# A change to a kernel

A Trainium2 kernel in Tile. Each change is traced through the code before it is run; then its result is given, and at the end why.

## The inputs

From the reference program:

~~~python
D_MODEL = 1024
BATCH = 1
SEQ = 2048
DEPTH = 1
DEC_BATCH = 1
DEC_SEQ = 2048
PAST_LEN = 128
HEAD_DIM = 64
N_HEADS = 8
N_KV_HEADS = 2
Q_PER_KV = N_HEADS // N_KV_HEADS
ATTN_WIDTH = N_HEADS * HEAD_DIM
KV_WIDTH = N_KV_HEADS * HEAD_DIM
N_FGROUPS = 8
FGROUP_DIM = 64
F_WIDTH = N_FGROUPS * FGROUP_DIM
MIX_WIDTH = ATTN_WIDTH + F_WIDTH
IN_WIDTH = ATTN_WIDTH + 2 * KV_WIDTH + ATTN_WIDTH + F_WIDTH + F_WIDTH
PLE_DIM = 256
GRID_W = 64
Q_BLOCK = 128
ROPE_THETA = 10000.0
EPS = 1e-6
kernel_name = "hybrid_gqa_fnet_encoder"
_drawn_inputs = setup_inputs
def setup_inputs(seed: int = 0) -> dict:
    key = jax.random.key(seed)
    ks = jax.random.split(key, 16)
    f32 = jnp.float32
    nrm = lambda k, shape, s: jax.random.normal(k, shape, f32) * s
    return {
        "x_prompt": nrm(ks[0], (BATCH, SEQ, D_MODEL), 1.0),
        "x_sample": nrm(ks[1], (DEC_BATCH, DEC_SEQ, D_MODEL), 1.0),
        "p_prompt": nrm(ks[2], (DEPTH, BATCH, SEQ, PLE_DIM), 1.0),
        "p_sample": nrm(ks[3], (DEPTH, DEC_BATCH, DEC_SEQ, PLE_DIM), 1.0),
        "g_norm": 1.0 + nrm(ks[4], (DEPTH, D_MODEL), 0.02),
        "w_in": nrm(ks[5], (DEPTH, D_MODEL, IN_WIDTH), D_MODEL ** -0.5),
        "g_q": 1.0 + nrm(ks[6], (DEPTH, HEAD_DIM), 0.02),
        "g_k": 1.0 + nrm(ks[7], (DEPTH, HEAD_DIM), 0.02),
        "w_fmix": nrm(ks[8], (DEPTH, N_FGROUPS, FGROUP_DIM, FGROUP_DIM), FGROUP_DIM ** -0.5),
        "w_out": nrm(ks[9], (DEPTH, MIX_WIDTH, D_MODEL), MIX_WIDTH ** -0.5),
        "g_ple": 1.0 + nrm(ks[10], (DEPTH, D_MODEL), 0.02),
        "w_ple_gate": nrm(ks[11], (DEPTH, D_MODEL, D_MODEL), D_MODEL ** -0.5),
        "w_ple": nrm(ks[12], (DEPTH, PLE_DIM, D_MODEL), PLE_DIM ** -0.5),
        "g_final": 1.0 + nrm(ks[13], (D_MODEL,), 0.02),
    }
def setup_inputs(seed=0):
    import zlib
    import numpy as np
    out = dict(_drawn_inputs(seed))
    spreads = {}
    factors = {'g_norm': 7.738,
     'g_q': 8.0,
     'g_k': 8.0,
     'g_ple': 64.0,
     'g_final': 7.503,
     'p_prompt': 2.987,
     'p_sample': 2.979,
     'w_ple_gate': 4.461,
     'w_ple': 2.982}
    for name, (base, spread) in spreads.items():
        noise = np.random.default_rng([zlib.crc32(name.encode()), seed]).standard_normal(out[name].shape)
        drawn = base * np.exp(spread * noise) if base else spread * noise
        out[name] = __import__('jax').numpy.asarray(drawn.astype(out[name].dtype))
    for name, factor in factors.items():
        out[name] = (out[name] * factor).astype(out[name].dtype)
    return out
~~~

## The kernel

This version passes the check below. Parts that the changes do not touch are left out, as marked.

~~~python
import math
from contextlib import ExitStack
import numpy as np
import concourse.bass as bass
import concourse.tile as tile
import concourse.bass_isa as bass_isa
from concourse import mybir
F32 = mybir.dt.float32
F16 = mybir.dt.float16
I32 = mybir.dt.int32
AF = mybir.ActivationFunctionType
ALU = mybir.AluOpType
AX = mybir.AxisListType
PSUM = bass.MemoryType.PSUM
SEQ = 2048
DM = 1024
NT = 16
HD = 64
EPS = 1e-6
U_SC = 2.0 ** 8
W_EXP = 14
QK_EXP = 9
# ... lines 23 to 29 stand in the diff
NW = 16
AH = 2
FP = 2
RATE = 1.15
# ... lines 34 to 39 stand in the diff
_E = mybir.EngineType
ALL = {_E.PE, _E.Activation, _E.DVE, _E.Pool, _E.SP}
SPLIT3 = ((0, 0), (0, 1), (1, 0))
def token_order():
    p = np.arange(64)
    order = np.zeros((NT, 128), int)
    order[0, :64] = 16 * p
    order[8, :64] = 16 * p + 8
    for t in (0, 8):
        order[t, 64:] = (SEQ - order[t, :64]) % SEQ
    order[0, 64] = SEQ // 2
    p = np.arange(128)
    for t in range(1, 8):
        order[t] = 16 * (p // 16 + 8 * (p % 16)) + t
        order[t + 8] = SEQ - order[t]
    return order
def shape_constants():
    f = np.float32
    order = token_order()
    inv = (f(10000.0) ** (-np.arange(16, dtype=f) / f(16))).astype(f)
    row = np.repeat(np.arange(32, dtype=f), 64)
    col = np.tile(np.arange(64, dtype=f), 32)
    ar, ac = row[:, None] * inv, col[:, None] * inv
    ang = np.concatenate([ar, ar, ac, ac], -1).astype(np.float64)
    rope = np.concatenate([np.cos(ang), np.sin(ang)], -1).astype(f)
    rope = rope[order]
    groups = [[0, 16, 32, 48], [8, 24, 40, 56]]
    for t in range(1, 8):
        groups += [[t + 16 * i for i in range(4)], [16 - t + 16 * i for i in range(4)]]
    c1 = np.zeros((3, 128, 128))
    for v, t in enumerate((0, 8, 1)):
        r = (order[t] - t) // 16
        for g, ms in enumerate(groups):
            for i, m in enumerate(ms):
                a = 2 * np.pi * ((r * m) % 128) / 128
                c1[v, :, 8 * g + 2 * i] = np.cos(a)
                c1[v, :, 8 * g + 2 * i + 1] = np.cos(np.pi * r) if m == 0 else -np.sin(a)
    def spectrum(g, tok):
        re, im = np.zeros(128), np.zeros(128)
        m = tok % 128
        conj = m > 64
        mm = 128 - m if conj else m
        i, slot = (0, 1) if mm == 64 else (groups[g].index(mm), 0)
        for t in range(NT):
# ... lines 84 to 87 left out
            re[(2 * i + slot) * 16 + t], im[(2 * i + slot) * 16 + t] = w.real, w.imag
            if mm not in (0, 64):
# ... lines 90 to 116 left out
class Build:
    def __init__(self, ctx, tc, a, y):
# ... lines 119 to 123 left out
        self.st = ep(tc.tile_pool(name="st", bufs=2))
        self.psF = ep(tc.tile_pool(name="psF", bufs=1, space=PSUM))
        self.psG = ep(tc.tile_pool(name="psG", bufs=2, space=PSUM))
        self.grouped, self.last_stores = False, nc.sync
        self.psX, self.nx = None, 0
        self.dq, self.d1, self.nflush, self.bg = None, [], 0, iter(())
        self.slow, self.passed, self.step = [], set(), 0
# ... lines 131 to 134 left out
        self.qTd = [d(f"qTd{s}", (NT, 128, 8, 128), F16) for s in range(2)]
        self.kTd = [d(f"kTd{s}", (2, 128, NT // 2, 3, 128), F16) for s in range(2)]
        self.vd = [d(f"vd{s}", (2, 128, NT, 64), F32) for s in range(2)]
        self.gd = [d(f"gd{s}", (128, NT, 512), F32) for s in range(2)]
        self.gfd = [d(f"gfd{s}", (NT, 128, 512), F32) for s in range(2)]
        self.fod = [d(f"fod{s}", (NT, 128, 512), F32) for s in range(2)]
# ... lines 141 to 143 left out
    def bank(self):
        self.nx += 1
        if self.grouped:
            p, n = (self.psF, "ps_f") if self.psX is None else (self.psG, "ps_g")
        elif self.psX is not None and self.nx % 8 < 5:
            p, n = self.psX, "ps_x"
        else:
            p, n = (self.psF, "ps_f") if self.nx % (8 if self.psX is not None else 3) % 5 == 2 else (self.psG, "ps_g")
        return p.tile([128, 512], F32, name=n)
    def group_bank(self):
        p, n = (self.psX, "ps_x") if self.psX is not None else (self.psG, "ps_g")
        return p.tile([128, 512], F32, name=n)
    def defer(self, fn, first=False):
        if self.dq is None:
            fn()
            return [-1]
        tk = [None]
        def go():
            fn()
            tk[0] = self.nflush
        (self.d1 if first else self.dq).append(go)
        return tk
    def defer_slow(self, fn):
        if self.dq is None:
            fn()
            return [-1]
        tk = [None]
        def go():
            fn()
            tk[0] = self.nflush - 1
        self.slow.append(go)
        return tk
# ... lines 176 to 182 left out
    def flush(self):
        self.flush1()
        q, self.dq = self.dq, []
# ... lines 186 to 188 left out
    def after(self, ticket, more=0):
        while self.dq is not None and (ticket[0] is None or self.nflush <= ticket[0] + more):
            yield None
    def keep(self, name, shape, dt=F32):
        return self.const.tile(shape, dt, name=name, tag=name)
    def rsqrt(self, x, n, u="", e=None, st=None):
# ... lines 195 to 201 left out
        for it in range(3):
# ... lines 203 to 207 left out
            if e is self.nc.vector:
# ... lines 209 to 216 left out
    def pow2(self, name, m, exp):
        nc, st = self.nc, self.st
        mm = st.tile([128, 1], F32, name="p2_mm")
        nc.gpsimd.partition_all_reduce(mm[:], m, 128, bass_isa.ReduceOp.max)
        return self.pow2_all(name, mm, exp)
    def pow2_all(self, name, mm, exp):
        nc, st = self.nc, self.st
        p = st.tile([128, 1], F32, name="p2_p")
        nc.vector.tensor_scalar(out=p[:], in0=mm[:], scalar1=1e-30, scalar2=None, op0=ALU.max)
# ... lines 226 to 241 left out
    def weights(self, blocks, stage, ahead):
# ... lines 243 to 252 left out
        for b, (name, src, cols, g, dest) in enumerate(blocks):
# ... lines 254 to 258 left out
            if g is not None:
# ... lines 260 to 264 left out
            mm = st.tile([128, 1], F32, name="p2_mm")
            nc.gpsimd.partition_all_reduce(mm[:], m1[:], 128, bass_isa.ReduceOp.max)
            yield 0.0
            s, i = self.pow2_all("w_" + name, mm, W_EXP)
            self.sc[name] = i
            if g is not None:
# ... lines 271 to 274 left out
            for k in range(8):
                w = sl.pop(8 * b + k)
                f = gs[:, k:k + 1] if g is not None else s[:]
# ... lines 278 to 283 left out
    def weight_far(self, name, src, cols, g, pool):
# ... lines 285 to 294 left out
        for k in range(nk):
            load(k + ahead)
            self.defer(lambda w=sl.pop(k), k=k: nc.vector.tensor_reduce(
# ... lines 298 to 300 left out
        def scale():
            m = mx
            if g is not None:
# ... lines 304 to 309 left out
            if g is not None:
# ... lines 311 to 313 left out
        self.defer(scale)
# ... lines 315 to 317 left out
        for k in range(nk):
# ... lines 319 to 322 left out
            def low(k=k, w=w, o=o):
# ... lines 324 to 326 left out
            self.defer(low)
            yield
    def embed_rows(self, pool):
        nc, st = self.nc, self.st
        src = [self.a[n].rearrange("a o (t r) d -> r (a o t) d", t=NT) for n in ("p_prompt", "p_sample")]
        self.ptd = nc.dram_tensor("ptd", (2 * NT, 128, 4, 128), F16, kind="Internal").ap()
        self.pb = self.keep("pb", [128, 2 * NT])
        tl = {}
        def load(i):
            if i < NT:
                tl[i] = pool.tile([128, 2, 256], F32, name="p_in", tag="w2k", bufs=self.nw2k)
                j = 2 * i % NT
                nc.sync.dma_start(tl[i][:], src[2 * i // NT][:, j:j + 2, :])
# ... lines 340 to 343 left out
        for i in range(NT):
# ... lines 345 to 368 left out
    def mm(self, ps, lhs, rhs, n=512, ks=8):
        i = 0
        for k in range(ks):
            for ia, ib in SPLIT3:
                self.nc.tensor.matmul(ps, lhs(ia, k), rhs(ib, k), start=(i == 0), stop=(i == 3 * ks - 1))
                i += 1
            if k + 1 < ks:
                yield 3 * n / 2400
        yield 3 * n / 2400
# ... lines 378 to 398 left out
    def setup2(self, tmp):
        nc, a, st = self.nc, self.a, self.st
        self.gqk = []
        for n in ("g_q", "g_k"):
# ... lines 403 to 414 left out
            self.gqk.append(t)
    def channel_map(self, pool):
# ... lines 417 to 425 left out
        for v in range(2):
            ps = self.bank()
# ... lines 428 to 457 left out
    def scales3(self):
        for n in ("pg0", "pg1"):
            self.sc["h_" + n] = self.scaled("h_" + n, self.sc[n][:], 0.5 / U_SC)
        for n in ("wp0", "wp1"):
            h = self.scaled("h_" + n, self.sc[n][:], 0.5 * 2.0 ** -W_EXP)
            self.sc["p_" + n] = self.keep("p_" + n, [128, 2 * NT])
            self.nc.vector.tensor_scalar(out=self.sc["p_" + n][:], in0=self.pb[:], scalar1=h[:], scalar2=None,
                                         op0=ALU.mult)
    def xrow(self, s, t):
        v = self.a["x_prompt" if s == 0 else "x_sample"]
        return v.rearrange("o (t r) d -> t (o r) d", t=NT)[t]
    def project(self, P, PU, W, early, wkv, wq, wga, bg, mid):
        nc, st = self.nc, self.st
        CH, NC = 2, NT // 2
        order = [0] * NC + [1] * NC
        steps = [(s, order[:i].count(s)) for i, s in enumerate(order)]
# ... lines 474 to 477 left out
        ok = lambda j: j is not None and 0 <= j < n
# ... lines 479 to 487 left out
        def load_x(i, tt):
# ... lines 489 to 491 left out
                X.setdefault(i, []).append(x)
# ... lines 493 to 501 left out
        def newton(iq, iu, sq):
            ms = P.tile([128, 11 * CH], F32, name="n_ms", bufs=2)
            q, u = ms[:, :10 * CH].rearrange("p (t h) -> p t h", t=CH), ms[:, 10 * CH:]
            if sq is not None:
# ... lines 506 to 512 left out
            if iu is not None:
# ... lines 514 to 518 left out
            if iu is not None:
                R[iu] = r[:, 10 * CH:]
            if sq is not None:
# ... lines 522 to 527 left out
        def hi_u(i):
            HL[i] = []
            for tt in range(CH):
                hl = PU.tile([128, 2, DM], F16, name="hl", bufs=2)
                nc.scalar.activation(hl[:, 0, :], X[i][tt][:], AF.Copy, scale=R[i][:, tt:tt + 1])
                HL[i].append(hl)
# ... lines 534 to 544 left out
        def mm_q(i, tt):
            PQ[i, tt] = self.bank()
            uc = U[i]
            self.drain(self.mm(PQ[i, tt][:], lambda b, k: uc[:, tt, b, k, :], lambda b, k: W["q"][:, b, k, :]))
        def mm_kv(i, tt):
            PK[i, tt] = self.bank()
            uc = U[i]
            self.drain(self.mm(PK[i, tt][:, :256], lambda b, k: uc[:, tt, b, k, :], lambda b, k: W["kv"][:, b, k, :],
                               256))
        def mm_tile(i, tt):
# ... lines 555 to 567 left out
            def late():
                nc.vector.tensor_reduce(out=self.vmax[s][:, t:t + 1], in_=pkv[:, 128:256], op=ALU.max, axis=AX.X,
                                        apply_absolute_value=True)
                stores_next.append(lambda: nc.sync.dma_start(
# ... lines 572 to 604 left out
        def hi_q(i):
# ... lines 606 to 609 left out
            for b, x in enumerate((t1[:, :, 8:10, :], KD[i][:])):
                nc.scalar.activation(ks[:, :, b].rearrange("p v t d -> p t v d"), x, AF.Copy)
            QS[i] = qs, ks
        def lo_q(i):
# ... lines 614 to 624 left out
            for tt in range(CH):
# ... lines 626 to 628 left out
                stores_next.append(lambda t=t, qT=qT: self.last_stores.dma_start(self.qTd[s][t], qT[:]))
# ... lines 630 to 632 left out
            stores_next.append(lambda: self.last_stores.dma_start(self.kTd[s][:, :, c].rearrange("v p y r -> p v y r"), kT[:]))
        def sweep_part(us):
            while us > 0 and sweeps:
                try:
                    us -= next(sweeps[0])
                    if done:
                        done.append(True)
# ... lines 640 to 646 left out
        def append(i):
            sweeps.append(self.sweep_chunk(*steps[i], U.pop(i), P, self.WF))
        def make_u(i, iq=None):
            sq = square_z(iq) if iq is not None else None
# ... lines 651 to 654 left out
            if iq is not None:
# ... lines 656 to 659 left out
        def iteration(i):
            nonlocal stores, stores_next
# ... lines 662 to 696 left out
            if ok(i):
                mm_tile(i, 1)
                append(i)
# ... lines 700 to 751 left out
        append(0)
# ... lines 753 to 762 left out
        done.append(True)
# ... lines 764 to 770 left out
        append(1)
# ... lines 772 to 776 left out
    def sweep_f(self, s, c, uc, pool, W):
# ... lines 778 to 781 left out
        def first(tt):
            t = c * CH + tt
            pf = self.bank()
# ... lines 785 to 789 left out
        for tt in range(CH):
            ps = self.bank()
            yield from self.mm(ps[:], lambda b, k: uc[:, tt, b, k, :], lambda b, k: W["f"][:, b, k, :])
            F[tt] = w2k("ft")
            nc.scalar.activation(F[tt][:], ps[:], AF.Copy, scale=self.sc["inv_f"][:])
        for tt in range(CH):
            t = c * CH + tt
            ps = self.bank()
            yield from self.mm(ps[:], lambda b, k: uc[:, tt, b, k, :], lambda b, k: W["gf"][:, b, k, :])
# ... lines 799 to 802 left out
    def sweep_ga(self, s, c, uc, pool, W):
# ... lines 804 to 807 left out
        for r in range(4):
            ps = self.bank()
            yield from self.mm(ps[:, :n], lambda b, k: W["ga"][:, b, k, r * 128:(r + 1) * 128],
                               lambda b, k: uc[:, :, b, k, :], n)
            gt = w2k("gat")
            def more(r=r, gt=gt):
                nc.vector.tensor_reduce(out=self.tmax[s][:, c * 4 + r:c * 4 + r + 1], in_=gt[:, :n], op=ALU.max,
                                        axis=AX.X, apply_absolute_value=True)
                nc.gpsimd.dma_start(self.agd[s][1, r * 128:(r + 1) * 128, c * n:(c + 1) * n], gt[:, :n])
            self.silu2(gt[:, :n], ps[:, :n], self.sc["h_ga"], w2k("th"), more)
    def silu2(self, out, z, half, th, then):
# ... lines 819 to 821 left out
        self.defer(lambda: nc.vector.scalar_tensor_tensor(out=out, in0=th[:, :n], scalar=1.0, in1=z,
                                                          op0=ALU.add, op1=ALU.mult), True)
        self.defer(then)
    def fourier2(self, pool, hook):
# ... lines 826 to 835 left out
        C, G, GF, todo = {}, {}, {}, []
# ... lines 837 to 846 left out
        def loads(t):
            if t < 16:
                todo.extend([lambda: load_c(t), lambda: load_g(t, 0), lambda: load_g(t, 1)])
            if 0 <= t - 1 < 16:
                todo.extend([lambda: load_gf(t - 1, 0), lambda: load_gf(t - 1, 1)])
        def step():
            for _ in range(-(-len(todo) // 4) if len(todo) > 4 else 1):
                if todo:
                    todo.pop(0)()
        def mix(t, fT, fx):
            fo = [w2k("fo") for _ in range(2)]
            for y in (1, 0):
                ps = self.bank()
                for r in range(4):
                    o = ps[:, r * 128:(r + 1) * 128]
                    x = fx if y else None
                    nc.tensor.matmul(o, fT[:, r, y, :], self.bd[:, y, r, :], start=True, stop=x is None)
                    if x is not None:
                        nc.tensor.matmul(o, x[:, r, :], self.bd[:, 0, r, :], start=False, stop=True)
                if y:
                    nc.scalar.activation(fo[1][:], ps[:], AF.Copy)
                    step()
# ... lines 869 to 880 left out
            self.defer(both, True)
            self.tick = self.defer(lambda: self.defer(lambda: self.defer(lambda: self.defer(fin))))
            step()
            yield 0.86
        cx = pool.tile([128, 128], F32, name="c2x", bufs=1)
        for t in range(FP):
            loads(t)
            while todo:
                todo.pop(0)()
# ... lines 890 to 895 left out
        for t in range(16):
            if t == 10:
                yield from self.after(half, 3)
# ... lines 899 to 903 left out
            for i in range(2):
                ps = self.bank()
# ... lines 906 to 911 left out
                step()
                yield 0.86
                u = next(prev, None)
                if u is not None:
                    yield u
            if t % 8 == 0:
# ... lines 918 to 920 left out
                ps = self.bank()
# ... lines 922 to 929 left out
        yield from self.after(self.tick, 3)
    def unit_order(self):
        units = []
        for s in range(2):
            a, b = [[(s, kv, t) for t in range(NT)] for kv in range(2)]
            head, tail = (a[:LAG], []) if s else ([], b[NT - LAG:])
            a, b = a[len(head):], b[:NT - len(tail)]
            mix = sorted([((i + 0.5) / len(a), 0, x) for i, x in enumerate(a)] +
                         [((i + 0.5) / len(b) + 1e-3, 1, x) for i, x in enumerate(b)])
            units += head + [x for _, _, x in mix] + tail
        return units
    def attention(self, kvp):
# ... lines 942 to 944 left out
        last = {units[u][:2]: u for u in range(n)}
# ... lines 946 to 956 left out
        def load_q(u):
# ... lines 958 to 961 left out
            for b, q in enumerate((q1, q2)):
# ... lines 963 to 965 left out
        def scores(u, j):
# ... lines 967 to 969 left out
            todo = [] if j else [(kone, MR.pop(u))]
            todo += [(k[:, j % 4, y], Q[u][b]) for y, b in ((1, 0), (1, 1), (2, 0))]
            if j == 0:
                S[u] = [self.psS.tile([128, 512], F32, name="ps_s") for e in range(2)]
            for i, (w, q) in enumerate(todo):
                for e in range(2):
                    sl = slice(64 * e, 64 * e + 64)
                    nc.tensor.matmul(S[u][e][:], w[sl], q[sl].rearrange("p h q -> p (h q)"), start=j == i == 0,
                                     stop=i + 1 == len(todo), skip_group_check=True)
# ... lines 979 to 983 left out
            elif j > 1:
                nc.gpsimd.tensor_tensor(out=ACC[u][:], in0=ACC[u][:], in1=p[:], op=ALU.add)
            if j == 7:
                nc.gpsimd.tensor_tensor(out=ACC[u][:, 0, :], in0=ACC[u][:, 0, :], in1=ACC[u][:, 1, :], op=ALU.add)
                del Q[u], S[u]
                if u == last[s, kv]:
                    for b in range(2):
                        del kt[s, kv, b]
        def maxima(u, k, first=False):
            s, kv, t = units[u]
            h, half = k // 2, k % 2
            if first:
                ps = [self.psX.tile([128, 512], F32, name="ps_x")[:] for _ in range(2)]
# ... lines 997 to 1008 left out
            for c, x in enumerate(ps if first else [pm[:]]):
# ... lines 1010 to 1020 left out
        def max_rows(u, ps):
            nc.tensor.matmul(ps, nm[:], self.ident[:], start=True, stop=True)
            MR[u] = mr = kvp.tile([128, 4, 128], F16, name="mr", bufs=1)
            nc.vector.tensor_tensor(out=mr[:], in0=ps.unsqueeze(1).to_broadcast([128, 4, 128]),
                                    in1=own[:].unsqueeze(2).to_broadcast([128, 4, 128]), op=ALU.mult)
        def pv(u, j0):
# ... lines 1027 to 1036 left out
            if j0 + PVG == 8:
                if u == last[s, kv]:
# ... lines 1039 to 1041 left out
        def gather(u):
            o = O.pop(u)
            tb = pool.tile([128, 2, 128], F32, name="tb", bufs=1)
            at = pool.tile([128, 2, 128], F32, name="at", bufs=2)
# ... lines 1046 to 1055 left out
            self.defer(lambda: self.defer(add))
        def sums(u, ps):
            acc = ACC.pop(u)
            av = acc[:, 0, :].rearrange("p (c e q) -> p e c q", e=2, q=128)
            for e in range(2):
                nc.tensor.matmul(ps[64 * e:64 * e + 64], self.ones[:], av[:, e], start=True, stop=True)
        def divide(u, r):
            s, kv, t = units[u]
            at = AT.pop(u)
            x = at[:].rearrange("p c q -> p (c q)")
            nc.vector.reciprocal(r, r)
            nc.vector.tensor_tensor(out=x, in0=x, in1=r, op=ALU.mult)
            def store():
                nc.sync.dma_start(self.agd[s][0, kv * 256:(kv + 1) * 256, t * 128:(t + 1) * 128].rearrange(
                    "(c p) q -> p c q", p=128), at[:])
                self.passed.add((s, kv, t))
            self.defer(store)
        for kv in range(2):
            load_kv(0, kv)
            load_q(kv)
        nm = kvp.tile([128, 128], F32, name="nm", bufs=1)
        nc.gpsimd.memset(nm[:], 0.0)
        kone = kvp.tile([128, 128], F16, name="kone", bufs=1)
        nc.gpsimd.memset(kone[:], K_ONE)
        own = kvp.tile([128, 4], F32, name="own", bufs=1)
        nc.gpsimd.tensor_tensor(out=own[:], in0=self.ident[:, 0:4], in1=self.ident[:, 64:68], op=ALU.add)
        def lead(g):
            v, k = divmod(g + AHEAD, 8)
            if v < n:
                yield from maxima(v, k, g < 0)
            if k == 1 and 0 <= v - 1 < n:
                negate(v - 1)
        def leads():
            for g in range(-AHEAD, 0):
                yield from lead(g)
                yield
                if g == -2:
                    max_rows(0, self.bank()[:, 0:128])
        self.ahead = leads()
        pool = yield 0.0
        self.ones = pool.tile([128, 64], F32, name="ones", bufs=1)
        nc.gpsimd.memset(self.ones[:], 1.0)
        fresh = {last[0, kv]: kv for kv in range(2)}
        for g in range(8 * n + 7):
            self.step = g
            self.flush()
            u, j = g // 8, g % 8
            if j == 0 and 0 <= u and u + 2 < n:
                load_q(u + 2)
            if j == 4 and u - 1 in fresh:
                load_kv(1, fresh[u - 1])
# ... lines 1107 to 1124 stand in the diff
        nc.vector.tensor_reduce(out=m[:, 0:1], in_=self.tmax[s][:], op=ALU.max, axis=AX.X)
        nc.vector.tensor_reduce(out=m[:, 1:2], in_=self.vmax[s][:], op=ALU.max, axis=AX.X)
        nc.vector.tensor_reduce(out=m[:, 2:3], in_=self.fmax[s][:], op=ALU.max, axis=AX.X)
    def mix_scale(self, s, mm):
        nc, st = self.nc, self.st
        b = st.tile([128, 1], F32, name="mxb")
        nc.vector.tensor_scalar(out=b[:], in0=mm[:, 0:1], scalar1=mm[:, 1:2], scalar2=self.sc["a_bound"][:],
                                op0=ALU.mult, op1=ALU.mult)
        nc.vector.tensor_tensor(out=b[:], in0=b[:], in1=mm[:, 2:3], op=ALU.max)
        sc, inv = self.pow2_all(f"mix{s}", b, W_EXP)
        iv = [self.mul1(f"mixo{s}{n}", inv[:], self.sc[f"wo{n}"][:]) for n in range(2)]
        return sc, iv
    def mix(self, s, out):
        nc, st = self.nc, self.st
        m = self.small.tile([128, 64], F32, name="mx4", bufs=1)
        nc.gpsimd.memset(m[:], 0.0)
        yield from self.after(self.defer(lambda: self.mix_max(s, m)))
        ps = self.bank()
        nc.tensor.matmul(ps[0:64, 0:128], m[:], self.ident[:], start=True, stop=True)
        r, mm = [st.tile([128, 4], F32, name=f"mx4{b}", bufs=1) for b in "rs"]
        nc.vector.memset(r[:], 0.0)
        nc.vector.tensor_reduce(out=r[0:64, 0:1], in_=ps[0:64, 0:128], op=ALU.max, axis=AX.X)
        nc.vector.tensor_scalar(out=m[:], in0=self.ident[:, 0:64], scalar1=r[:, 0:1], scalar2=None, op0=ALU.mult)
        yield from self.after([self.nflush])
        ps = self.bank()
        for e in range(2):
            nc.tensor.matmul(ps[64 * e:64 * e + 64, 0:64], self.ones[:], m[:], start=True, stop=True)
        nc.vector.tensor_copy(mm[:, 0:3], ps[:, 0:3])
        yield None
        yield from self.after(self.defer(lambda: out.append(self.mix_scale(s, mm))))
    def outp(self, pool0, ow, open_pool):
        nc, st = self.nc, self.st
        N2 = 2 * NT
        yv = [self.y[s].rearrange("o (t r) d -> t (o r) d", t=NT) for s in range(2)]
        X, M, PT, HT, IN, TK, TM = ({} for _ in range(7))
        ok = lambda t: 0 <= t < N2
        def load(t):
            ag = pool0.tile([128, 3, 4, 128], F32, name="ag", bufs=1)
            IN[t] = ag
            d = self.agd[t // NT].rearrange("a (k p) c -> a p k c", p=128)[:, :, :, t % NT * 128:(t % NT + 1) * 128]
            return [
                lambda: nc.sync.dma_start(ag[:, 0], d[0]),
                lambda: nc.sync.dma_start(ag[:, 2], d[1]),
                lambda: nc.sync.dma_start(ag[:, 1].rearrange("p k q -> p (k q)"), self.fod[t // NT][t % NT]),
                *[lambda: None] * PAD,
                lambda: TM.update({t: self.defer(lambda: nc.gpsimd.tensor_tensor(
                    out=ag[:, 0], in0=ag[:, 0], in1=ag[:, 2], op=ALU.mult))}),
            ]
        def load_x(t):
            X[t] = pool.tile([128, DM], F32, name="h", bufs=4)
            nc.sync.dma_start(X[t][:], self.xrow(t // NT, t % NT))
        def split(t):
            ag = IN.pop(t)[:, 0:2].rearrange("p a k q -> p (a k) q")
            msc = mix[t // NT][0]
            mh = pool0.tile([128, 2, 8, 128], F16, name="mh", bufs=MB)
            fT = pool0.tile([128, 2, 4, 128], F16, name="mT", bufs=MB)
            M[t] = mh, fT
            nc.scalar.activation(mh[:, 0], ag, AF.Copy, scale=msc[:])
            turn = lambda b: nc.sync.dma_start_transpose(fT[:, b], mh[:, b, 4:8, :].rearrange("p k q -> p (k q)"))
            turn(0)
            def low():
                nc.vector.scalar_tensor_tensor(out=mh[:, 1], in0=ag, scalar=msc[:], in1=mh[:, 0],
                                               op0=ALU.mult, op1=ALU.subtract)
                turn(1)
            return self.defer_slow(low)
        def load_p(t):
            PT[t] = pool.tile([128, 4, 128], F16, name="pT", bufs=2)
            nc.sync.dma_start(PT[t][:], self.ptd[t])
        def out1(t, n):
            mh, fT = M[t]
            def fin(ps):
                x = X[t]
                nc.vector.scalar_tensor_tensor(
                    out=x[:, n * 512:(n + 1) * 512], in0=ps[:], scalar=mix[t // NT][1][n][:],
                    in1=x[:, n * 512:(n + 1) * 512], op0=ALU.mult, op1=ALU.add)
            return (lambda b, k: mh[:, b, k, :] if k < 4 else fT[:, b, k - 4, :],
                    lambda b, k: ow[f"wo{n}"][b][:, k, :], fin)
        def out3(t, n):
            hT = HT[t]
            def fin(ps):
                sl = slice(n * 512, (n + 1) * 512)
# ... lines 1206 to 1212 stand in the diff
                    def last():
                        nc.vector.scalar_tensor_tensor(out=pp[:], in0=th[:], scalar=1.0, in1=pp[:], op0=ALU.add,
# ... lines 1215 to 1243 stand in the diff
                for ia, ib in SPLIT3:
                    for g, sl, a, z in ((up, slice(0, 64), i == 0, False), (low, slice(64, 128), False, i == 23)):
                        if g is not None:
                            nc.tensor.matmul(g[0][:], g[1](ia, k)[sl], g[2](ib, k)[sl], start=a, stop=z,
                                             skip_group_check=True)
                    i += 1
# ... lines 1250 to 1261 stand in the diff
            if u == 0:
                sq = pool.tile([128, 2, DM], F16, name="h_hl", bufs=1)[:, 0, :]
            else:
                sq = pool.tile([128, DM], F16, name="sq", bufs=1)[:]
            nc.scalar.activation(sq, X[t][:], AF.Square, accum_out=ss[:, u:u + 1])
        def norm(ss):
            ms = st.tile([128, 2], F32, name="h_ms")
            e = nc.vector if self.dq is None else nc.gpsimd
            e.tensor_scalar(out=ms[:], in0=ss[:], scalar1=1.0 / DM, scalar2=EPS, op0=ALU.mult, op1=ALU.add)
            r = self.rsqrt(ms[:], 2, "h", e)
            q = st.tile([128, 1], F32, name="h_r")
            e.tensor_scalar(out=q[:], in0=r[:, 0:1], scalar1=U_SC, scalar2=None, op0=ALU.mult)
            return q, r
        def out4(t, r):
            x = X.pop(t)
            def fin():
                last = t == N2 - 1
                for i in range(1 + last):
                    sl = slice(512 * i, 512 * i + 512 if last else DM)
                    nc.vector.scalar_tensor_tensor(out=x[:, sl], in0=x[:, sl], scalar=r[:, 1:2], in1=gfin[:, sl],
                                                   op0=ALU.mult, op1=ALU.mult)
                    (nc.sync if last else nc.gpsimd).dma_start(yv[t // NT][t % NT][:, sl], x[:, sl])
            return self.defer_slow(fin)
        def out2(t, q):
            hl = pool.tile([128, 2, DM], F16, name="h_hl", bufs=1)
            HT[t] = hT = pool.tile([128, 2, 8, 128], F16, name="hT", bufs=2)
            x = X[t]
            nc.scalar.activation(hl[:, 0, :], x[:], AF.Copy, scale=q[:])
            nc.sync.dma_start_transpose(hT[:, 0, :, :], hl[:, 0, :])
            def fin():
                nc.vector.scalar_tensor_tensor(out=hl[:, 1, :], in0=x[:], scalar=q[:], in1=hl[:, 0, :],
                                               op0=ALU.mult, op1=ALU.subtract)
                nc.sync.dma_start_transpose(hT[:, 1, :, :], hl[:, 1, :])
            return self.defer_slow(fin)
        def ready(t):
            while not self.passed.issuperset((t // NT, kv, t % NT) for kv in range(2)):
                yield None
        def prep(t):
            yield from ready(t)
            for f in load(t) + (list(later) if t == 1 else []):
                f()
                yield None
            if t == NT // 2:
                yield from self.mix(1, mix)
            yield from self.after(TM.pop(t), 1)
            while MB == 1 and t - 1 in M:
                yield None
            tm.append(split(t))
        def along(g, pr):
            for us in g:
                for _ in range(round(us / 0.648) if us else 0):
                    next(pr, None)
                poll()
                yield us
        def poll():
            while due and (self.dq is None or self.nflush >= due[0][0]):
                due.pop(0)[1]()
        def wait(d, t):
            while t not in d:
                yield None
                poll()
            yield from self.after(d.pop(t))
        def middle(t):
            ss = st.tile([128, 2], F32, name="h_ss")
# ... lines 1326 to 1331 stand in the diff
                HT.pop(t - 2)
            if ok(t):
                square(t, 0, ss)
            q, r = norm(ss)
            def late():
                if ok(t):
                    tk[t] = out2(t, q)
                if ok(t - 2):
                    t4[t - 2] = out4(t - 2, r)
            due.append((self.nflush + 4, late))
            if self.dq is None:
                poll()
        mix = []
        yield from self.mix(0, mix)
        yield from ready(0)
        first = load(0)
        for f in first[:-1]:
            f()
        yield from self.after([self.nflush], 3)
        first[-1]()
        yield from self.after(TM.pop(0), 2)
        yield from self.after(split(0), 1)
        yield "go"
# ... lines 1355 to 1380 stand in the diff
                load_x(t + 1)
                yield from pr
                yield from self.after(tm.pop())
    def drain(self, g):
        for _ in g:
            pass
    def interleave(self, att, fill, total, steps):
        budget, done, n, live = 0.0, 0.0, float(steps), True
        self.dq = []
        for share in att:
            if n > 0:
                budget += max(total - done - budget, 0.0) / n * share
                n -= share
            budget = min(budget, CAP)
            while budget > 0 and live:
                try:
                    us = next(fill)
                except StopIteration:
                    live = False
                    break
                if us is None:
                    break
                budget -= us
                done += us
        self.flush()
        self.flush()
        self.run_slow(99)
        self.dq = None
    def run(self):
        nc, tc, a = self.nc, self.tc, self.a
        w_in = a["w_in"][0]
        cols = dict(q=(0, 512), kv=(512, 768), ga=(768, 1280), f=(1280, 1792), gf=(1792, 2304))
        pool = lambda n, b=1, **k: tc.tile_pool(name=n, bufs=b, reuse_waits="tile", **k)
        w_stack = ExitStack()
        with pool("psA", 5, space=PSUM) as self.psX, pool("A", side="right") as A:
            with pool("A1", side="right") as A1:
                u_stack = ExitStack()
                AU = u_stack.enter_context(pool("AU", side="right"))
                def early():
                    u_stack.close()
# ... lines 1421 to 1427 left out
                manual = tc.manual_schedule(engines=ALL)
# ... lines 1429 to 1432 left out
                held = {}
                def places(tags, m):
                    def stage(k, cols):
                        if k % m == 0:
                            tag, n = tags[k // m]
                            held[tag, k // m] = A1.tile([128, m, cols], F32, name="w_" + tag, tag=tag, bufs=n)
                        t = held[tags[k // m][0], k // m]
                        if k % m == m - 1:
                            del held[tags[k // m][0], k // m]
# ... lines 1442 to 1477 left out
        self.psX = None
# ... lines 1479 to 1481 left out
        self.psS = att_stack.enter_context(pool("psS", 2, space=PSUM))
        self.psM = att_stack.enter_context(pool("psM", 1, space=PSUM))
        self.psO = att_stack.enter_context(pool("psO", 1, space=PSUM))
        fill_stack = ExitStack()
        def att():
            yield self.atts.send(AP)
            yield from self.atts
        def fill():
            self.nw2k = NW
            self.small = C0 = fill_stack.enter_context(pool("C0", side="right"))
            with pool("B", side="right") as B:
                self.bd = B.tile([128, 2, 4, 128], F32, name="bd")
                ow = {}
                def wload(n, k, pool):
                    if k == 0:
                        w = pool.tile([128, 2, 8, 512], F16, name="w_" + n, tag="w16")
                        ow[n] = [w[:, b] for b in range(2)]
                    for b in range(2):
                        nc.sync.dma_start(ow[n][b][:, 2 * k:2 * k + 2, :], self.wd[n][:, b, 2 * k:2 * k + 2, :])
                wl = [lambda n=n, k=k, p=p: wload(n, k, p)
                      for n, p in (("wo0", WP), ("wo1", WP), ("pg0", WP1), ("pg1", WP)) for k in range(4)]
                self.WF.clear()
                calls = []
                def hook(n=1):
                    calls.append(n)
                    for _ in range(n if n > 1 else len(calls) % 2):
                        if wl:
                            wl.pop(0)()
                out, go = iter(()), None
                for us in self.fourier2(B, hook):
                    if us == "half":
                        out = self.outp(C0, ow, lambda: fill_stack.enter_context(pool("C", side="right")))
                        continue
                    go = go or next(out, None)
                    yield us
                hook(16)
            while not go:
                yield None
                go = next(out)
            yield from out
        with tc.manual_schedule(engines={_E.PE, _E.Activation, _E.DVE, _E.SP}):
            f = fill()
# ... lines 1524 to 1530 stand in the diff
    def out_consts(self, pool):
        nc, a = self.nc, self.a
        wp = [pool.tile([128, 2, 2, 512], F16, name=f"wp{n}") for n in range(2)]
        gfin = pool.tile([128, DM], F32, name="gfin")
        return (wp, gfin), [lambda n=n: nc.sync.dma_start(wp[n][:], self.wd[f"wp{n}"]) for n in range(2)] + [
            lambda: nc.sync.dma_start(gfin[:], a["g_final"].rearrange("(o d) -> o d", o=1).to_broadcast([128, DM]))]
_INS = ["x_prompt", "x_sample", "p_prompt", "p_sample", "g_norm", "w_in", "g_q", "g_k", "w_fmix", "w_out",
        "g_ple", "w_ple_gate", "w_ple", "g_final"]
_CONSTS = ["c_rope", "c_dft1", "c_dft2", "c_dft2x", "c_m12", "c_ident"]
def build(tc, args, outs):
    with ExitStack() as ctx:
        Build(ctx, tc, args, outs).run()
def arrange(inputs):
    order = token_order().reshape(-1)
    src = {n: np.ascontiguousarray(inputs[n]) for n in _INS}
    for n in ("x_prompt", "x_sample", "p_prompt", "p_sample"):
        src[n] = np.ascontiguousarray(src[n][..., order, :])
    src.update(shape_constants())
    return src
def restore(y):
    out = np.empty_like(y)
    out[:, token_order().reshape(-1)] = y
    return out
def kernel(**inputs):
    import concourse.bacc as bacc
    from concourse.bass_utils import run_bass_kernel_spmd
    nc = bacc.Bacc("TRN2", target_bir_lowering=False, num_devices=1)
    arrays, args = {}, {}
    src = arrange(inputs)
    for name, arr in src.items():
        arrays[f"in_{name}"] = arr
        args[name] = nc.dram_tensor(f"in_{name}", arr.shape, mybir.dt.from_np(arr.dtype), kind="ExternalInput").ap()
    outs = [nc.dram_tensor(f"out_{i}", (1, SEQ, DM), F32, kind="ExternalOutput").ap() for i in range(2)]
    with tile.TileContext(nc) as tc:
        build(tc, args, outs)
    r = run_bass_kernel_spmd(nc, [arrays], core_ids=[0])
    return tuple(restore(r.results[0][f"out_{i}"]) for i in range(2))
~~~

## The check

Each version is built for the chip and then run in the instruction-level simulator with its race detector on. The run must end, and the outputs must be finite and agree with the reference within bounds. A version can fail by a data race, a semaphore race, a deadlock, NaN or inf, wrong values, a read of memory that it has not written, or a refusal by the build. The simulator fills memory that was never written with NaN and refuses most reads of bytes that still belong to an earlier tile. Tile gives a tile its slot at its first write; tiles of one tag take their slots in the order in which the code first writes them, while other ready work may be reordered; a deadlock over slots is found when the kernel is built.

## Change 1, to the kernel above

~~~diff
--- before.py
+++ after.py
@@ -23,7 +23,7 @@
 V_SC = 2.0 ** -18
 K_ONE = 2.0 ** 12
 CAP = 5.0
-FILL = 781.0
+FILL = 765.0
 AHEAD = 13
 PVG = 4
 NBF = 5
@@ -34,6 +34,7 @@
 FIRST, SLOW = 30, 0.85
 LAG = 3
 P32 = 7
+WHOLE = 2 * NT - 2
 STOPS = (6, 9, 12, 15, 18)
 MB = 2
 PAD = 6
@@ -1107,18 +1108,16 @@
             if 0 <= u < n:
                 scores(u, j)
             self.drain(lead(g))
+            if j == 4 and 0 <= u - 1 < n:
+                ps = self.bank()
+                sums(u - 1, ps[:, 0:256])
+                divide(u - 1, ps[:, 0:256])
             heavy = (g - 1) % PVG == PVG - 1 and 0 <= g - 1 < 8 * n
             if heavy:
                 self.run_slow(2 if j == 0 else 1)
                 pv((g - 1) // 8, (g - 1) % 8 - PVG + 1)
-            if j == 4:
-                ps = self.bank()
-                if u > 0:
-                    sums(u - 1, ps[:, 0:256])
-                if u + 1 < n:
-                    max_rows(u + 1, ps[:, 256:384])
-                if u > 0:
-                    divide(u - 1, ps[:, 0:256])
+            if j == 6 and u + 1 < n:
+                max_rows(u + 1, self.bank()[:, 0:128])
             yield 0 if heavy else RATE if g >= 8 * n // 2 else 1 if g > FIRST else SLOW
     def mix_max(self, s, m):
         nc = self.nc
@@ -1206,7 +1205,7 @@
                 th = pool.tile([128, 512], F32, name="th", bufs=1)
                 nc.scalar.activation(th[:], ps[:], AF.Tanh, scale=self.sc[f"h_pg{n}"][:])
                 x, h = X[t], self.sc[f"p_wp{n}"][:, t:t + 1]
-                def embed():
+                def products():
                     pp = self.bank()
                     self.drain(self.mm(pp[:], lambda b, k: PT[t][:, 2 * b + k, :], lambda b, k: wp[n][:, b, k, :],
                                        ks=2))
@@ -1215,29 +1214,38 @@
                                                        op1=ALU.mult)
                         nc.vector.scalar_tensor_tensor(out=x[:, sl], in0=pp[:], scalar=h, in1=x[:, sl],
                                                        op0=ALU.mult, op1=ALU.add)
-                    TK[t] = self.defer(last)
-                return embed
+                    nonlocal ticket
+                    ticket = TK[t] = self.defer(last)
+                return products
             return (lambda b, k: hT[:, b, k, :], lambda b, k: ow[f"pg{n}"][b][:, k, :], fin)
-        def slot(up):
+        def slot(up, whole):
             low = held.pop() if held else None
-            if low is not None and (low[4] or self.psX is not None):
+            if low is not None and (low[4] or whole):
                 j = st.tile([128, 1], F32, name="seen")
                 nc.vector.tensor_copy(j[:], low[0][:, 0:1])
-            if up is not None and self.psX is None:
+            if up is not None and not whole:
                 up = (self.group_bank(), *up, not started)
                 started.append(True)
                 held.append(up)
                 yield from halves(up, low)
-            else:
-                if low is not None:
-                    yield from halves(None, low)
-                if up is not None:
-                    ps = self.group_bank()
-                    yield from self.mm(ps[:], up[0], up[1])
-                    more = up[2](ps)
-                    if more is not None:
-                        more()
-                        yield 1.28
+                return
+            if low is not None:
+                yield from halves(None, low)
+            if up is not None:
+                ps = self.group_bank()
+                for i, us in enumerate(self.mm(ps[:], up[0], up[1])):
+                    yield us
+                    yield from embed(i >= 4)
+                yield from self.after(ticket)
+                yield from end(up[2](ps))
+        def embed(now=False):
+            if todo and (now or self.dq is None or self.step % 8 in (1, 2, 7)):
+                todo.pop()()
+                yield 1.48
+        def end(more):
+            if more is not None:
+                todo.append(more)
+                yield from embed()
         def halves(up, low):
             i = n = 0
             for k in range(8):
@@ -1250,12 +1258,12 @@
                     if i in STOPS:
                         yield 0.216 * (i - n)
                         n = i
+                        yield from embed(i >= 12)
+            yield from self.after(ticket)
             n = self.nflush
             more = low[3](low[0]) if low is not None else None
             yield 0.216 * (24 - STOPS[-1])
-            if more is not None:
-                more()
-                yield 1.48
+            yield from end(more)
             if self.dq is not None and self.nflush == n:
                 yield None
         def square(t, u, ss):
@@ -1326,6 +1334,7 @@
             if not (ok(t) and ok(t - 2)):
                 nc.gpsimd.memset(ss[:], 1.0)
             if ok(t - 2):
+                yield from embed(True)
                 yield from self.after(TK[t - 2])
                 square(t - 2, 1, ss)
                 PT.pop(t - 2)
@@ -1355,26 +1364,25 @@
         pool = open_pool()
         (wp, gfin), later = self.out_consts(pool)
         load_x(0)
-        held, started, due, tm, tk, t4 = [], [], [], [], {}, {}
+        ticket = [-1]
+        todo, held, started, due, tm, tk, t4 = [], [], [], [], [], {}, {}
         self.grouped = True
         for t in range(N2 + 2):
             pr = prep(t + 1) if ok(t + 1) else iter(())
             if ok(t):
-                yield from along(slot(out1(t, 0)), pr)
+                yield from along(slot(out1(t, 0), t >= WHOLE), pr)
                 if t == 1:
                     yield from middle(0)
-                yield from along(slot(out1(t, 1)), pr)
+                yield from along(slot(out1(t, 1), t >= WHOLE), pr)
                 load_p(t)
                 M.pop(t)
             if ok(t - 1):
                 yield from wait(tk, t - 1)
-                yield from along(slot(out3(t - 1, 0)), pr)
-            elif t:
-                yield from along(slot(None), pr)
+                yield from along(slot(out3(t - 1, 0), t >= WHOLE), pr)
             if t:
                 yield from middle(t)
             if ok(t - 1):
-                yield from along(slot(out3(t - 1, 1)), pr)
+                yield from along(slot(out3(t - 1, 1), t >= WHOLE), pr)
             if ok(t + 1):
                 if ok(t - 3):
                     yield from wait(t4, t - 3)
@@ -1524,7 +1532,7 @@
             self.interleave(att(), f, FILL, 8 * 64 * (PVG - 1) // PVG * (1 + RATE) / 2 + 7 * RATE)
         self.step = 10 ** 9
         att_stack.close()
-        with pool("psD", 5, space=PSUM) as self.psX, tc.manual_schedule(engines={_E.PE}):
+        with pool("psD", 5, space=PSUM) as self.psX:
             self.drain(f)
         fill_stack.close()
         w_stack.close()
~~~

### Trace

1. Hunks in order.
- `FILL` goes from 781 to 765. `WHOLE = 30` is new.
- Attention loop: `sums`/`divide` move ahead of `run_slow`/`pv` at j == 4. `max_rows` moves to j == 6 with a bank of its own.
- `embed` becomes `products`, which sets a shared `ticket`.
- `slot` takes `whole` instead of testing `psX`. Products go into `todo` and are run by a new `embed`.
- `halves` embeds at the stops and waits on `ticket`. `middle` forces an embed.
- `slot(None)` for t = 33 is removed.
- The tail loses its manual schedule for PE.

2. Names. `ticket = [-1]` and `todo` are bound in `outp` before the first slot runs, and `nonlocal ticket` stands before its use in `products`. `NT` is defined above `WHOLE`. These bind.

3. `max_rows` at j == 6. `lead` at j = 4 has g + 13 = 8(u+2) + 1, so `negate(u+1)` runs there. At j = 6 `nm` holds unit u+1, and the next negate is at j = 4 of the next unit. `MR.pop(u+1)` is in `scores(u+1, 0)`, two steps later. The one `mr` slot was last read by `scores(u, 0)`, six steps earlier. Unit 0 still comes from `leads()` at g == -2. The last unit, n-1, gets its rows at u = n-2. This closes.

4. `sums` before `pv` at j == 4. `pv` there has j0 = (g-1)%8-3 = 0, which concerns unit u. `sums(u-1)` and `divide(u-1)` need `ACC` and `AT` of u-1, whose last pv is at j = 0. For u = n, g = 8n+4 lies within `range(8 * n + 7)`. Lines 1027 to 1055 are partly left out, but nothing printed ties unit u's pv to unit u-1's division. The old guard `u > 0` and the new `0 <= u - 1 < n` agree over that range.

5. Can the single psF slot deadlock? With `grouped` true and `psX` None, `bank()` gives psF to `sums`, `max_rows` and `products`. A product's reader `last` is deferred, while `divide` and the `mr` product are emitted at once on DVE. If `sums` were written after a product whose `last` was not yet issued, DVE would stand at `reciprocal` ahead of `last`, a cycle. The loop calls `self.flush()` at the start of every step, before the attention part. A product of the preceding fill turn, forced ones at step 3 or 5 included, therefore has its `last` on DVE first. No cycle arises there.

6. Could two products, or a `fin` depending on PE work behind a blocked product, precede `last` on DVE? A new product only comes from an out3 `fin`, and both paths run `yield from self.after(ticket)` before `fin`. That same line keeps `th` (bufs=1) safe: the earlier `last` is issued before the next tanh. It needs the earlier product to have run already, which the next step counts.

7. Does `todo` ever hold two? In `halves`, the lows by slot are: out1(t,0) finishes out3(t-2,1); out1(t,1) finishes out1(t,0); out3(t-1,0) finishes out1(t,1); out3(t-1,1) finishes out3(t-1,0). `embed(i >= 12)` is reached at stops 12, 15 and 18, so a pending product runs before that slot's `end`. In a whole slot `embed(i >= 4)` is reached within eight yields. At t = 30, slot out1(30,0) runs the low of out3(28,1), with any (28,0) product forced at stop 12. The (28,1) product is then forced in the following mm. At most one is pending.

8. Reuse of `pT` (bufs=2). `load_p(t)` takes the slot of PT[t-2], and the last product reading that one is out3(t-2,1). It is queued at the end of out1(t,0) and forced during out1(t,1), before `load_p(t)`. For t = 31, out3(29,1) ends in trip 30 and is forced in out1(31,0). The name is popped in `middle` only after `embed(True)` and the `TK` wait. The order holds.

9. `TK` keys. `middle(2)` reads TK[0]: both products of row 0 have run by out1(2,1). At t = 32, (30,1) is forced in out3(31,0). At t = 33, out3(31,1) may still be queued, and `yield from embed(True)` runs it before `self.after(TK[31])`. A last `square` on an incomplete row is excluded.

10. Removal of `slot(None)`. From t = 30 all slots are whole, so `held` is emptied in out1(30,0) and never filled again. At t = 32 and 33 nothing is left to finish.

11. Row tiles. `halves` writes one bank first from rows 0:64, then from rows 64:128. The Trainium skill's PSUM page says that different row tiles may not access one bank at the same time. In steady state the new up matmul stands between them, and it waits for the psG slot that the previous low's reader frees. Where there is no partner, the `seen` copy makes the low matmuls wait: `low[4] or whole` covers the first group and the t = 30 transition. Embedded products use other banks.

12. The tail without manual PE order. There `dq` is None, so readers follow at once in code order and tickets are -1. Would half groups still run in it? A rough count: Fourier around 60 µs, trip 0 about 10, each later trip 4 × 5.18 + 2 × 1.48 = 23.7. Through trip 29 this is about 757, against `FILL` 765, so attention ends near t = 30. Stalls could leave it earlier. Half groups would then run under the scheduler, where same-bank PE writes keep queue order. In code order a low's predecessor on rows 64:128 is the previous low, issued just after the up it must not meet. In the tail `group_bank()` takes psD with 5 slots, so the new up matmul need not wait for the previous low's reader. This stays a possible, not a certain, conflict.

13. Tail banks: psD 5, psF 1 and psG 2 make eight. A held group in psG beside a product in psG fits two slots.

14. Weighing. No certain fault was found. The riskiest access is the product in psF ahead of `sums`, closed by `self.flush()` at each step and `self.after(ticket)`. The remaining doubt is half groups in the unordered tail. The forecast is a pass.

Verdict before the run: it passes the check (chance of passing: 75 in 100).

### Result

The version passed the check. It also gave the right result on a Trainium2 chip.

## Why change 1 passed

A near version deadlocked:

~~~text
DeadlockException: Deadlock detected!
Tile pT_21644 (needed by I-21645, InstDMACopy from kernel.py::1191) is waiting for a slot of tag 'pT' (without tag= or offset=, a tile's tag is its name) of pool 'C' (bufs=2); all of that tag's slots are held by pT_20548, pT_21129.
If the tiles on a line above must be live at the same time, raise bufs= for their tag or give some of them another tag.
  line 1569, in kernel: with tile.TileContext(nc) as tc:
~~~

From that version to this one:

~~~diff
--- before.py
+++ after.py
@@ -24,5 +24,5 @@
 K_ONE = 2.0 ** 12
 CAP = 5.0
-FILL = 781.0
+FILL = 765.0
 AHEAD = 13
 PVG = 4
@@ -1215,5 +1215,6 @@
                         nc.vector.scalar_tensor_tensor(out=x[:, sl], in0=pp[:], scalar=h, in1=x[:, sl],
                                                        op0=ALU.mult, op1=ALU.add)
-                    TK[t] = self.defer(last)
+                    nonlocal ticket
+                    ticket = TK[t] = self.defer(last)
                 return products
             return (lambda b, k: hT[:, b, k, :], lambda b, k: ow[f"pg{n}"][b][:, k, :], fin)
@@ -1233,7 +1234,8 @@
             if up is not None:
                 ps = self.group_bank()
-                for us in self.mm(ps[:], up[0], up[1]):
+                for i, us in enumerate(self.mm(ps[:], up[0], up[1])):
                     yield us
-                    yield from embed()
+                    yield from embed(i >= 4)
+                yield from self.after(ticket)
                 yield from end(up[2](ps))
         def embed(now=False):
@@ -1243,5 +1245,4 @@
         def end(more):
             if more is not None:
-                yield from embed(True)
                 todo.append(more)
                 yield from embed()
@@ -1258,5 +1259,6 @@
                         yield 0.216 * (i - n)
                         n = i
-                        yield from embed()
+                        yield from embed(i >= 12)
+            yield from self.after(ticket)
             n = self.nflush
             more = low[3](low[0]) if low is not None else None
@@ -1363,4 +1365,5 @@
         (wp, gfin), later = self.out_consts(pool)
         load_x(0)
+        ticket = [-1]
         todo, held, started, due, tm, tk, t4 = [], [], [], [], [], {}, {}
         self.grouped = True
~~~

The easiest place to break is the `pT` tag with `bufs=2`. `load_p(t)` takes the slot of `PT[t-2]`, and its last reader is the product of `out3(t-2, 1)`. That product enters `todo` at the end of slot `out1(t, 0)`; only slot `out1(t, 1)` lies between it and `load_p(t)`. The line that keeps it right is `yield from embed(i >= 12)`: stops 12, 15 and 18 force the product inside that slot. In whole slots `embed(i >= 4)` does the same.

The near version called plain `embed()` there. While `dq` is not None, that runs only at `self.step % 8 in (1, 2, 7)`, so steps 3 to 6 could let a whole slot pass. Its `embed(True)` in `end` did not help, because it stood under `if more is not None` and the group finished in `out1(t, 1)` is `out1(t, 0)`, whose `fin` returns None. `load_p(t)` was then written before the product. The message fits: a DMA needs a third `pT` while two tiles hold both slots. It does not name the other side; likely the load held back later DMAs on its queue, for which PE work ahead of the product waited. The rule, a slot is free only after its tile's last accessor, comes from Tile's slot handling and the message.

The trace in hindsight. The forecast was right. Step 8 decided it: "forced during out1(t,1), before `load_p(t)`", resting on step 7's count of stops 12, 15 and 18 and of eight yields in a whole slot. Both recount correctly, and the near version fails where that force is absent.



Step 4 rests partly on left-out lines of `pv` and `gather`, step 5 on the left-out parts of `flush`. Step 12's "Fourier around 60 µs" is a guess; the 10 for trip 0 is two slots of 24 × 0.216 = 5.18, and 4 × 5.18 + 2 × 1.48 = 23.7 recounts. The doubt of step 12, half groups in the tail without manual PE order, produced no fault in this version's check or chip run; half groups actually reaching that tail is not shown by any run.

To carry over. When work that reads a tile is moved into a queue run only at certain steps, find the next first write under that tile's tag that needs its slot and check that some line forces the queued read before it, even on the path where the conditional flush is skipped.
